# Transformer block: state-space mixer, attention and squared-ReLU MLP

A Trainium2 kernel in raw Bass, and a series of changes to it. Each change is traced through the code, then its result is given.

The kernel normalizes 256 tokens, transposes them with TensorE, and streams weight chunks through eight `raw` buffers that the sync queue loads. ScalarE rounds each chunk into `w_hi`; VectorE (chunks 3 and 7) and GpSimd (the others) compute the remainder `w_lo`; both live in rings of `RING` = 4. TensorE consumes the chunks unit by unit: state-space windows, attention windows, the output projection and the MLP, with PSUM bank pairs for the units and `M0`, `M1` for small products. Many scratch buffers share bytes through fixed `at=` offsets. Order between engines, and between most dependent instructions of one engine, comes from counted semaphores such as `chunk_used`, `hi_ready`, `xg_ready` and `consts`.

## The inputs

The reference program's inputs, by name, type and shape:

~~~text
x: float32 [1, 256, 2048]
norm_mix_g: float32 [1, 2048]
w_in: float32 [1, 2048, 12352]
q_norm_g: float32 [1, 128]
k_norm_g: float32 [1, 128]
rel_bias: float32 [32, 16]
conv_w: float32 [1, 5, 4096]
conv_b: float32 [1, 4096]
dt_bias: float32 [1, 2, 32]
a_log: float32 [1, 2, 32]
d_skip: float32 [1, 32]
ssd_norm_g: float32 [1, 2048]
w_out: float32 [1, 4096, 2048]
norm_mlp_g: float32 [1, 2048]
w_up: float32 [1, 2048, 8192]
w_down: float32 [1, 8192, 2048]
~~~

## The kernel

This version passes the check below. Parts that the changes do not touch are left out, as marked.

~~~python
import math
from contextlib import ExitStack
import numpy as np
import concourse.bass as bass
from concourse import mybir
P = 128
SEQ, D_MODEL, D_FF = 256, 2048, 8192
HEADS, HEAD_DIM = 16, 128
SSM_HEADS, SSM_DIM, GROUPS = 32, 64, 8
PER_GROUP = SSM_HEADS // GROUPS
CONV_DIM = 4096
TAPS = 5
IN_W = 12352
BUCKETS = 32
EPS = 1e-6
PATTERNS = ((128, 1), (512, 4), (2048, 16))
TT = SEQ // P
UNIT = 512
KT = 16
CH = 8
KC = KT // CH
RING = 4
X_SPLIT = 1280
DVE_CHUNKS = (3, 7)
POOL_CHUNKS = tuple(j for j in range(CH) if j not in DVE_CHUNKS)
WIN = 3 * CH
LEAD = 3
COL_Q, COL_K, COL_V, COL_Z, COL_X = 0, 2048, 4096, 6144, 8192
COL_B, COL_C, COL_DT = 10240, 11264, 12288
GROUP_SLOT = (0, 12)
CONV_SLOTS = {0: (0, 1), 1: (2,), 6: (3,), 7: (4,)}
ROW = 384
# ... lines 33 to 47 left out
def build(nc, x, norm_mix_g, w_in, q_norm_g, k_norm_g, rel_bias, conv_w, conv_b, dt_bias, a_log,
          d_skip, ssd_norm_g, w_out, norm_mlp_g, w_up, w_down, bias_table, out):
    f32, f32r = mybir.dt.float32, mybir.dt.float32r
    ALU, ACT, AX = mybir.AluOpType, mybir.ActivationFunctionType, mybir.AxisListType
# ... lines 52 to 59 left out
    rel_rows = nc.dram_tensor("rel_rows", [HEADS, 512], f32).ap()
    rel_tiles = nc.dram_tensor("rel_tiles", [P, HEADS, ROW], f32).ap()
    decay_rows = nc.dram_tensor("decay_rows", [64, SEQ], f32).ap()
    with ctx:
        words = (nc.sbuf_usable_end - nc.sbuf_base - 64) // 32 * 8
        ctx.enter_context(nc.sbuf_tensor("arena", [P, words], f32))
        end = nc.sbuf_base
        top = [end - 4 * words]
        def place(name, shape, dt=f32, at=None):
            size = 4 * int(np.prod(shape[1:]))
            offset = top[0] if at is None else at
            if at is None:
                top[0] += (size + 31) // 32 * 32
                assert top[0] <= end, (name, top[0], end)
            return nc.alloc_sbuf_tensor_at(name, shape, dt, offset=offset)
# ... lines 75 to 82 left out
        hid_lo = place("hid_lo", [P, KT, SEQ], f32r, at=cat_base + KT * SEQ * 4)
        raw = [place(f"raw{j}", [P, KC, UNIT]) for j in range(CH)]
        w_hi = [place(f"w_hi{j}", [P, KC, UNIT], f32r) for j in range(RING)]
        w_lo = [place(f"w_lo{j}", [P, KC, UNIT], f32r) for j in range(RING)]
        ident = place("ident", [P, P])
        ones = place("ones", [P, P])
        parA = place("parA", [P, P])
        parB = place("parB", [P, 114])
        gqk = place("gqk", [P, 1])
        small = place("small", [P, 48])
        halfneg = place("halfneg", [P, 8])
        dskip = place("dskip", [P, 16])
        dskip_all = place("dskip_all", [P, SSM_HEADS])
# ... lines 96 to 99 left out
        rowsA = place("rowsA", [P, P], at=cat_base + 24576)
        rowsB = place("rowsB", [114, P], at=cat_base + 25088)
        relw = place("relw", [BUCKETS + 1, HEADS], at=cat_base + 25600)
        reltab = place("reltab", [BUCKETS + 1, 512], at=cat_base + 25664)
        relout = place("relout", [HEADS, 512], at=cat_base + 27712)
        junk2 = place("junk2", [P, D_MODEL], at=phase + 16384)
        rs_row = place("rs_row", [P, SEQ], at=phase + 24576)
        rs_diag = place("rs_diag", [P, TT, P], at=phase + 25600)
        xg = [place(f"xg{i}", [P, KC, SEQ], at=phase + 2048 * i) for i in range(2)]
        ssd = [cat_base, cat_base + 16384, cat_base + 32768, cat_base + 32768 + 16384]
        def at_of(cursor, size):
            offset = cursor[0]
            cursor[0] += size
            return offset
        lo1 = [cat_base + 32768]
        dt_raw = place("dt_raw", [P, KT, 64], at=at_of(lo1, 4096))
        dt_hi = place("dt_hi", [P, KT, 64], f32r, at=at_of(lo1, 4096))
        dt_lo = place("dt_lo", [P, KT, 64], f32r, at=at_of(lo1, 4096))
        lo2 = [cat_base + 32768]
        gate_t = place("gate_t", [P, 2, SEQ], at=at_of(lo2, 2048))
        gate = place("gate", [P, 2, SEQ], at=at_of(lo2, 2048))
        gate_sq = place("gate_sq", [P, 2, SEQ], at=at_of(lo2, 2048))
        xtok = place("xtok", [P, TT, SEQ], at=at_of(lo2, 2048))
        mean_sq = place("mean_sq", [P, SEQ], at=at_of(lo2, 1024))
        log_ms = place("log_ms", [P, SEQ], at=at_of(lo2, 1024))
        rnorm = place("rnorm", [P, SEQ], at=at_of(lo2, 1024))
        newton = place("newton", [P, SEQ], at=at_of(lo2, 1024))
        gate_n = gate_t
        hi1 = [phase + 4096]
        mask = place("mask", [P, 6, P], at=at_of(hi1, 3072))
        cbm = place("cbm", [P, 6, P], at=at_of(hi1, 3072))
        mix = [place(f"mix{i}", [P, 6, P], at=at_of(hi1, 3072)) for i in range(PER_GROUP)]
        decay = place("decay", [P, 2, PER_GROUP, SEQ], at=at_of(hi1, 8192))
        zs = place("zs", [P, 4, SEQ], at=at_of(hi1, 4096))
        conv_in = place("conv_in", [P, 2, 4, SEQ + 4], at=at_of(hi1, 8320))
        assert hi1[0] <= end, (hi1[0], end)
        lo3 = [cat_base]
        conv = place("conv", [P, 4, SEQ], at=at_of(lo3, 4096))
        conv_t = place("conv_t", [P, 4, SEQ], at=at_of(lo3, 4096))
        xbc = place("xbc", [P, 4, SEQ], at=at_of(lo3, 4096))
        lo4 = [cat_base + 32768 + 16384]
        dtv = {n: place("dt_" + n, [64, SEQ], at=at_of(lo4, 1024))
               for n in ("v", "e", "r", "z", "z2", "p", "soft", "a")}
# ... lines 143 to 165 left out
        psum = ctx.enter_context(nc.psum_tensor("psum", [P, 8, UNIT], f32))
        M0, M1 = psum[:, 6, :], psum[:, 7, :]
        def bank_pair(n):
            return psum[:, 2 * n:2 * n + 2, :]
        def tiles(n):
            return bank_pair(n).rearrange("p b (t s) -> p (b t) s", t=2)
        def sem(name):
            return ctx.enter_context(nc.semaphore(name))
        raw_in = [sem(f"raw_in{j}") for j in range(CH)]
        hi_ready, lo_pool, lo_dve, chunk_used = sem("hi_ready"), sem("lo_pool"), sem("lo_dve"), sem("chunk_used")
        x_in_s = [sem(f"x_in{t}") for t in range(TT)]
        table_in = sem("table_in")
        rows_in, relw_in, col_in, dtw_in, dskip_in = (sem(n) for n in (
            "rows_in", "relw_in", "col_in", "dtw_in", "dskip_in"))
        consts, pool_masks = sem("consts"), sem("pool_masks")
        x_sq, x_sq_dve, x_ms, x_rs, rs_diagonal, rs_spread, rs_row_in = (sem(n) for n in (
            "x_sq", "x_sq_dve", "x_ms", "x_rs", "rs_diagonal", "rs_spread", "rs_row_in"))
        params_t, params_ready, rel_done, rel_copied, rel_stored = (sem(n) for n in (
            "params_t", "params_ready", "rel_done", "rel_copied", "rel_stored"))
        xt_done, xg_ready, xh_ready, xl_ready = (sem(n) for n in ("xt_done", "xg_ready", "xh_ready", "xl_ready"))
        dt_hi_ready, dt_lo_ready, dt_done, dt_act, dt_step, dt_tok, decay_stored = (sem(n) for n in (
            "dt_hi_ready", "dt_lo_ready", "dt_done", "dt_act", "dt_step", "dt_tok", "decay_stored"))
        m0_free, m1_free = sem("m0_free"), sem("m1_free")
# ... lines 189 to 210 left out
        def positive(count):
            return not isinstance(count, int) or count > 0
# ... lines 213 to 217 left out
        MIX_UNITS = 24
        OUT_U = MIX_UNITS
        MLP_U = OUT_U + 8
        @block.sync
        def _(sp):
            def load(U, j, pieces):
                if positive(U):
                    wait_low(sp, U - 1, j)
                at = 0
                for src in pieces:
                    n = src.shape[-1]
                    sp.dma_start(raw[j][:, :, at:at + n], src).then_inc(raw_in[j], 16 * len_of[len(pieces)])
                    at += n
            len_of = {1: 3, 3: 1}
            def in_cols(j, c0, n=UNIT):
                return w_in_v[:, KC * j:KC * (j + 1), ds(c0, n)]
            def ssd_window(w, m):
                for s in range(WIN):
                    r, j = divmod(s, CH)
                    if r < 2:
                        g = 2 * w + r
                        load(3 * w + r, j, [in_cols(j, COL_X + 256 * g, 256), in_cols(j, COL_B + 128 * g, 128),
                                            in_cols(j, COL_C + 128 * g, 128)])
                        if m is None and s == 5:
                            sp.dma_start(dt_raw[:, :, :], w_in_v[:, :, COL_DT:COL_DT + 64]).then_inc(dtw_in, 16)
                            sp.dma_start(dtcol[:, 0:1], dt_bias[0].rearrange("d (h o) -> (d h) o", o=1)).then_inc(col_in, 16)
                            sp.dma_start(dtcol[:, 1:2], a_log[0].rearrange("d (h o) -> (d h) o", o=1)).then_inc(col_in, 16)
                            sp.dma_start(dskip_all[:, :], d_skip[0:1, :].broadcast_to([P, SSM_HEADS])).then_inc(dskip_in, 16)
                    else:
                        load(3 * w + r, j, [in_cols(j, COL_Z + UNIT * w)])
                    decay_loads(s, w, m)
            def load_decay(g):
                src = decay_rows.rearrange("(d h) s -> d h s", d=2)[:, ds(PER_GROUP * g, PER_GROUP), :]
                for d in range(2):
                    sp.dma_start(decay[:, d], src[d:d + 1].broadcast_to([P, PER_GROUP, SEQ])).then_inc(decay_in, 16)
            def decay_loads(s, w, m):
                if s == 13 and m is not None:
                    sp.wait_ge(args_ready, 8 * m + 4)
                    load_decay(2 * m + 1)
                if s == 23 and w is not None:
                    if positive(w):
                        sp.wait_ge(args_ready, 8 * w)
                    else:
                        sp.wait_ge(decay_stored, 32)
                    load_decay(2 * w)
# ... lines 263 to 303 left out
            def mlp_quarter(q):
                for n in range(4):
                    for j in range(CH):
                        load(MLP_U + 8 * q + n, j, [w_up_v[:, KC * j:KC * (j + 1), ds(2048 * q + UNIT * n, UNIT)]])
                for n in range(4):
                    for j in range(CH):
                        load(MLP_U + 8 * q + 4 + n, j, [w_down_v[:, ds(KT * q + KC * j, KC), UNIT * n:UNIT * (n + 1)]])
# ... lines 311 to 343 left out
            def low(U, j):
                i = j % RING
                pool.wait_ge(hi_ready, CH * U + j + 1)
                pool.tensor_tensor(w_lo[i][:, :, :], raw[j][:, :, :], w_hi[i][:, :, :].bitcast(f32),
                                   ALU.subtract).then_inc(lo_pool, 1)
            def unit(U):
                for j in POOL_CHUNKS:
                    low(U, j)
            def qk_root(n):
                pool.wait_ge(qk_ms, n + 1)
                pool.tensor_tensor(qk_s[:, 2, :], qk_s[:, 1, :], halfneg[:, :], ALU.pow).then_inc(qk_rs, 1)
# ... lines 355 to 369 left out
                att_window(a)
            with pool.Fori(OUT_U, MLP_U + 32) as U:
                unit(U)
        @block.scalar
        def _(act):
            act.dma_start(x_in[:, 1, :].rearrange("p (n c) -> p n c", c=UNIT), x_v[:, 1]).then_inc(x_in_s[1], 16)
            act.wait_ge(consts, 2)
            act.activation(junk[:, 0:1], ones[:, 0:1], ACT.Square).then_inc(table_in, 1)
            act.dma_start(reltab[:, :], bias_table).then_inc(relw_in, 16)
            act.wait_ge(consts, 4)
            act.dma_start(relw[0:BUCKETS, :], rel_bias).then_inc(relw_in, 16)
            act.wait_ge(table_in, 1)
            act.wait_ge(x_in_s[0], 16)
            act.activation(junk[:, :], x_in[:, 0, :], ACT.Square, accum_out=small[:, 0:1]).then_inc(x_sq, 1)
            act.wait_ge(x_in_s[1], 16)
            act.wait_ge(x_sq, 1)
            act.activation(junk[:, X_SPLIT:], x_in[:, 1, X_SPLIT:], ACT.Square, accum_out=small[:, 44:45]).then_inc(x_sq, 1)
            def x_high(R):
                r = R % 8
                act.wait_ge(xg_ready, R + 1)
                act.activation(actT_hi[:, KC * r:KC * r + KC, :], xg[R % 2][:, :, :], ACT.Copy).then_inc(xh_ready, 1)
            def high(U, j):
                act.wait_ge(raw_in[j], 48 * (U + 1))
                if positive(CH * U + j - RING + 1):
                    act.wait_ge(chunk_used, CH * U + j - RING + 1)
                act.activation(w_hi[j % RING][:, :, :], raw[j][:, :, :], ACT.Copy).then_inc(hi_ready, 1)
            def high_ahead(U0, s):
                n, j = divmod(s + LEAD, CH)
                high(U0 + n, j)
            def xbc_copy(G, i):
                act.wait_ge(chunk_used, 24 * G_pair(G, i) + CH * (i + 1))
                if not isinstance(G, int) or G > 1:
                    act.wait_ge(conv_step, 20 * (G - 1))
                act.wait_ge(consts, 8)
                act.activation(conv_in[:, i, :, 2:2 + SEQ], tiles(i), ACT.Copy).then_inc(xbc_in, 1)
            def G_pair(G, i):
                return (G - i) // 2 if isinstance(G, int) else pair_of[0]
            pair_of = [None]
            def z_tanh_of(m):
                act.wait_ge(chunk_used, 24 * (m + 1))
                act.wait_ge(gated, 2 * m + 1)
                act.activation(zs[:, :, :], tiles(2), ACT.Tanh, scale=0.5).then_inc(z_tanh, 1)
            def head_exp(H, h):
                act.wait_ge(args_ready, H + 1)
                act.activation(mix[h][:, :, :], mix[h][:, :, :], ACT.Exp).then_inc(decays_ready, 1)
            def conv_tanh_of(G):
                act.wait_ge(conv_step, 20 * (G + 1))
                act.activation(conv_t[:, :, :], conv[:, :, :], ACT.Tanh).then_inc(conv_tanh, 1)
            def ssd_slot(s, m, more=True):
                for i, o in enumerate(GROUP_SLOT):
# ... lines 420 to 424 left out
                        act.wait_ge(x_transposed, G + 1)
                        act.activation(xtok[:, :, :], M0.rearrange("p (t s) -> p t s", t=2), ACT.Copy)\
                            .then_inc(xtok_ready, 1)
                    if k == 8:
                        act.wait_ge(gated, G + 2)
                        act.activation(gate_sq[:, :, :], gate[:, :, :], ACT.Square).then_inc(gate_squared, 1)
                    if k == 8 and (i == 0 or more):
                        conv_tanh_of(G + 1)
                    if k == 10:
                        act.wait_ge(m1_free, G + 2)
                        act.activation(log_ms[:, :], mean_sq[:, :], ACT.Ln).then_inc(ln_ready, 1)
                        act.wait_ge(ln_ready, G + 1)
                        act.activation(rnorm[:, :], log_ms[:, :], ACT.Exp, scale=-0.5).then_inc(rn_ready, 1)
                    if k == 11:
                        act.wait_ge(normed, G + 1)
# ... lines 440 to 443 left out
            def qk_square(n, a):
                i = n_parity[0]
                act.wait_ge(chunk_used, 24 * (4 + a) + CH * (i + 1))
                if positive(n):
                    act.wait_ge(qk_ss, n)
                act.activation(sq_tmp[:, :, :], bank_pair(i), ACT.Square).then_inc(qk_sq, 1)
            n_parity = [0]
            def v_copy(a):
                act.wait_ge(chunk_used, 24 * (5 + a))
                act.wait_ge(att_lo, 4 * a + 1)
                act.activation(v_hi[:, :, :], bank_pair(2), ACT.Copy).then_inc(v_high, 1)
            def att_slot(s, g):
                for h in range(4):
                    H = 4 * g + h
                    if s == h + 1:
                        act.wait_ge(qk_transposed, H + 1)
                        act.activation(qkT_hi[:, h, 0, :], (M0, M1)[h % 2][:, 0:SEQ], ACT.Copy, scale=gqk[:, 0:1])
                        act.activation(qkT_hi[:, h, 1, :], (M0, M1)[h % 2][:, SEQ:2 * SEQ], ACT.Copy)\
                            .then_inc(qkT_high, 1)
                    if s == 6 + 4 * h:
                        act.wait_ge(neg_max, H + 1)
                        for t in range(TT):
                            ins = act.activation(prob[h % 2][:, t, :], prob[h % 2][:, t, :], ACT.Exp,
                                                 bias=soft[:, h % 2, 1, t:t + 1], accum_out=soft[:, h % 2, 2, t:t + 1])
                        ins.then_inc(probs, 1)
                    if s == 8 + 4 * h:
                        act.wait_ge(p_transposed, H + 1)
                        act.activation(pT_hi[:, :, :], M1.rearrange("p (t s) -> p t s", t=2), ACT.Copy)\
                            .then_inc(pT_high, 1)
                    if s == 10 + 4 * h:
                        act.wait_ge(pv_done, H + 1)
                        act.activation(cat_hi[:, ds(H, 1), :], M1[:, 0:SEQ].rearrange("p (o s) -> p o s", o=1),
                                       ACT.Copy).then_inc(att_hi, 1)
            high(0, 0)
            act.wait_ge(rs_spread, 1)
            act.activation(rs_row[:, :], bank_pair(2)[:, 0, 0:SEQ], ACT.Copy).then_inc(rs_row_in, 1)
            high(0, 1)
            for R in range(8):
                x_high(R)
                if R < 2:
                    high(0, R + 2)
                if 2 <= R < CH - 2:
                    high(0, R + 2)
            act.wait_ge(dtw_in, 16)
            act.activation(dt_hi[:, :, :], dt_raw[:, :, :], ACT.Copy).then_inc(dt_hi_ready, 1)
            act.wait_ge(col_in, 32)
            act.activation(dtcol[:, 2:3], dtcol[:, 1:2], ACT.Exp).then_inc(dt_act, 1)
            for s in range(CH - LEAD, WIN):
                high_ahead(0, s)
# ... lines 493 to 495 left out
                if s == 7:
                    act.wait_ge(dt_step, 2)
                    act.activation(dtv["e"][:, :], dtv["e"][:, :], ACT.Exp, scale=-1.0).then_inc(dt_act, 1)
                if s == 8:
                    act.wait_ge(rel_stored, 16)
# ... lines 501 to 569 left out
            for t in range(TT):
                act.wait_ge(added, 8)
                act.wait_ge(squared_mid, TT * 3 + t)
                act.activation(sq_junk[:, :], acc[:, 3, t, :], ACT.Square,
                               accum_out=ssum[:, t, 3:4]).then_inc(squared_mid, 1)
            def relu(U, n, q):
                act.wait_ge(chunk_used, CH * (U + 1))
# ... lines 577 to 579 left out
            def hid_high(n, q):
                act.wait_ge(relu_squared, 4 * q + n + 1)
                act.activation(hid_hi[:, 4 * n:4 * n + 4, :], relu_sq[:, :, :], ACT.Copy).then_inc(hid_hi_s, 1)
            def mlp_quarter(q, start):
                for s in range(start, 8 * CH):
                    n, j = divmod(s, CH)
                    high(MLP_U + 8 * q + n, j)
                    if 1 <= n <= 4 and j == 2:
                        relu(MLP_U + 8 * q + n - 1, n - 1, q)
                    if 1 <= n <= 4 and j == 3:
                        hid_high(n - 1, q)
# ... lines 591 to 594 left out
        def _(dve):
            tt_, ts_, stt_ = dve.tensor_tensor, dve.tensor_scalar, dve.scalar_tensor_tensor
            dve.sem_inc(gated, 1)
            dve.sem_inc(att_lo, 1)
            dve.sem_inc(logits, 2)
            dve.wait_ge(x_in_s[1], 16)
            dve.tensor_tensor_reduce(out=junk2[:, 0:X_SPLIT], in0=x_in[:, 1, 0:X_SPLIT], in1=x_in[:, 1, 0:X_SPLIT],
                                     scale=1.0, scalar=0.0, op0=ALU.mult, op1=ALU.add,
                                     accum_out=small[:, 1:2]).then_inc(x_sq_dve, 1)
            dve.wait_ge(x_sq_dve, 1)
            dve.wait_ge(x_sq, 2)
            tt_(small[:, 1:2], small[:, 1:2], small[:, 44:45], ALU.add).then_inc(x_sq_dve, 1)
            dve.wait_ge(x_sq_dve, 2)
            ts_(small[:, 2:4], small[:, 0:2], 1.0 / D_MODEL, EPS, ALU.mult, ALU.add).then_inc(x_ms, 1)
            dve.wait_ge(params_t, 1)
            dve.tensor_copy(parA[:, :], M0[:, 0:P]).then_inc(params_ready, 1)
            dve.tensor_copy(parB[:, :], M0[:, P:P + 114]).then_inc(params_ready, 1)
            dve.wait_ge(x_rs, 1)
            dve.wait_ge(pool_masks, 1)
            for t in range(TT):
                ts_(rs_diag[:, t, :], ident[:, :], small[:, 4 + t:5 + t], None, ALU.mult).then_inc(rs_diagonal, 1)
            def x_gain_root(R):
                dve.wait_ge(xt_done, R + 1)
                if positive(R - 1):
                    dve.wait_ge(xh_ready, R - 1)
                if positive(R - 1):
                    dve.wait_ge(xl_ready, R - 1)
                for k in range(KC):
                    ins = stt_(xg[R % 2][:, k, :], (M0, M1)[R % 2][:, SEQ * k:SEQ * (k + 1)],
                               parB[:, 64 + KC * R + k:65 + KC * R + k], rs_row[:, :], ALU.mult, ALU.mult)
                ins.then_inc(xg_ready, 1)
            def x_gain(R, g0):
                r = R % 8
                dve.wait_ge(xt_done, R + 1)
                if positive(R - 1):
                    dve.wait_ge(xh_ready, R - 1)
                if positive(R - 1):
                    dve.wait_ge(xl_ready, R - 1)
                gain = parB[:, g0 + KC * r:g0 + KC * r + KC].rearrange("p (t o) -> p t o", o=1)\
                    .broadcast_to([P, KC, SEQ])
                tt_(xg[R % 2][:, :, :], (M0, M1)[R % 2].rearrange("p (t s) -> p t s", t=KC), gain, ALU.mult)\
                    .then_inc(xg_ready, 1)
            def x_low(R):
                r = R % 8
                dve.wait_ge(xh_ready, R + 1)
                tt_(actT_lo[:, KC * r:KC * r + KC, :], xg[R % 2][:, :, :],
                    actT_hi[:, KC * r:KC * r + KC, :].bitcast(f32), ALU.subtract).then_inc(xl_ready, 1)
            def low(U, j):
                i = j % RING
                dve.wait_ge(hi_ready, CH * U + j + 1)
                tt_(w_lo[i][:, :, :], raw[j][:, :, :], w_hi[i][:, :, :].bitcast(f32), ALU.subtract).then_inc(lo_dve, 1)
            def low_ahead(U0, s):
                n, j = divmod(s + LEAD, CH)
# ... lines 648 to 658 left out
            def mix_head(G, h):
                H, w = 4 * G + h, mix[h]
                dve.wait_ge(decays_ready, H + 1)
                dve.wait_ge(cb_masked, G + 1)
                for k0, k1, src, col in ((0, 2, 3, H), (2, 3, 4, H), (3, 4, 3, 32 + H), (4, 6, 4, 32 + H)):
                    ins = stt_(w[:, k0:k1, :], w[:, k0:k1, :], tokp[:, src, ds(col, 1)], cbm[:, k0:k1, :],
                               ALU.mult, ALU.mult)
                ins.then_inc(scaled, 1)
                dve.wait_ge(scaled, H + 1)
                tt_(w[:, 0:6:5, :], w[:, 0:3:2, :], w[:, 3:6:2, :], ALU.add).then_inc(mix_ready, 1)
# ... lines 669 to 683 left out
            def silu(G):
                dve.wait_ge(conv_tanh, G + 1)
                stt_(xbc[:, :, :], conv_t[:, :, :], 1.0, conv[:, :, :], ALU.add, ALU.mult).then_inc(xbc_ready, 1)
# ... lines 687 to 692 left out
            def gate_group(G, i):
                dve.wait_ge(y_done, 4 * G + 8)
                for c in range(2):
                    ins = stt_(gate_t[:, c, :], xbc[:, c, :], dskip[:, ds(2 * G + c, 1)],
                               M0[:, SEQ * c:SEQ * (c + 1)], ALU.mult, ALU.add)
                ins.then_inc(m0_free, 1)
                dve.wait_ge(m0_free, G + 2)
                dve.wait_ge(z_ready, pair_of[0] + 1)
                tt_(gate[:, :, :], gate_t[:, :, :], zs[:, 2 * i:2 * i + 2, :], ALU.mult).then_inc(gated, 1)
            pair_of = [None]
            def group_mean(G):
                dve.wait_ge(norm_summed, G + 1)
                ts_(mean_sq[:, :], M1[:, 0:SEQ], 1.0 / (4 * 256), EPS, ALU.mult, ALU.add).then_inc(m1_free, 1)
            def group_norm(G):
# ... lines 707 to 714 left out
                rb = rnorm[:, :].rearrange("p (o s) -> p o s", o=1).broadcast_to([P, 2, SEQ])
                tt_(gate_n[:, :, :], gate[:, :, :], rb, ALU.mult).then_inc(normed, 1)
            def group_low(G):
                dve.wait_ge(normed, G + 1)
# ... lines 719 to 724 left out
            def z_silu(m):
                dve.wait_ge(z_tanh, m + 1)
                stt_(zs[:, :, :], zs[:, :, :], 1.0, tiles(2), ALU.add, ALU.mult).then_inc(z_ready, 1)
            def next_group(G, k):
                if k == 9:
# ... lines 730 to 732 left out
            def ssd_slot(s, m, more=True):
                pair_of[0] = m
                for i, o in enumerate(GROUP_SLOT):
                    G, k = 2 * m + i, s - o
                    if k == 2:
                        mask_cb(G)
                    if 2 <= k < 6:
                        mix_head(G, k - 2)
                    if k == 8:
                        gate_group(G, i)
                    if k == 9:
                        group_mean(G)
                    if k == 10:
                        group_norm(G)
                    if k == 11:
                        group_low(G)
                    if k in CONV_SLOTS and (i == 0 or more):
# ... lines 750 to 754 left out
            def qk_sum(n):
                dve.wait_ge(qk_sq, n + 1)
                sq = sq_tmp[:, :, :].rearrange("p t (h e) -> p (t h) e", e=HEAD_DIM)
                dve.tensor_reduce(qk_s[:, 0, :], sq, axis=AX.X, op=ALU.add).then_inc(qk_ss, 1)
                dve.wait_ge(qk_ss, n + 1)
                ts_(qk_s[:, 1, :], qk_s[:, 0, :], 1.0 / HEAD_DIM, EPS, ALU.mult, ALU.add).then_inc(qk_ms, 1)
            def qk_norm(n, i, a):
                dve.wait_ge(qk_rs, n + 1)
# ... lines 763 to 765 left out
                tt_(qk_n[i][:, :, :].rearrange("p t (h e) -> p (t h) e", e=HEAD_DIM),
                    bank_pair(i).rearrange("p t (h e) -> p (t h) e", e=HEAD_DIM), rs, ALU.mult).then_inc(qk_normed, 1)
            def att_slot(s, g):
                if s == 2:
                    dve.wait_ge(v_high, g + 1)
                    tt_(v_lo[:, :, :], bank_pair(2), v_hi[:, :, :].bitcast(f32), ALU.subtract).then_inc(v_low, 1)
                for h in range(4):
                    H = 4 * g + h
                    i = h % 2
                    if s == h + 1:
                        dve.wait_ge(qkT_high, H + 1)
                        stt_(qkT_lo[:, h, 0, :], (M0, M1)[i][:, 0:SEQ], gqk[:, 0:1],
                             qkT_hi[:, h, 0, :].bitcast(f32), ALU.mult, ALU.subtract)
                        tt_(qkT_lo[:, h, 1, :], (M0, M1)[i][:, SEQ:2 * SEQ], qkT_hi[:, h, 1, :].bitcast(f32),
                            ALU.subtract).then_inc(qkT_ready, 1)
                    if s == 5 + 4 * h:
                        dve.wait_ge(scores, H + 1)
                        dve.wait_ge(bias_in[i], 16 * (2 * g + h // 2 + 1))
                        dve.memset(small[:, 40:41], 0.0)
                        for t in range(TT):
                            ins = dve.tensor_tensor_reduce(
                                out=prob[i][:, t, :], in0=M0[:, SEQ * t:SEQ * (t + 1)],
                                in1=bias_t[i][:, P * (1 - t):P * (1 - t) + SEQ], scale=1.0, scalar=-3e38,
                                op0=ALU.add, op1=ALU.max, accum_out=soft[:, i, 0, t:t + 1])
                        ins.then_inc(logits, 1)
                        dve.wait_ge(logits, H + 3)
                        ts_(soft[:, i, 1, :], soft[:, i, 0, :], -1.0, None, ALU.mult).then_inc(neg_max, 1)
                    if s == 6 + 4 * h:
                        dve.wait_ge(probs, H + 1)
                        dve.reciprocal(soft[:, i, 3, :], soft[:, i, 2, :]).then_inc(recip, 1)
                        dve.wait_ge(recip, H + 1)
                        for t in range(TT):
                            ins = ts_(prob[i][:, t, :], prob[i][:, t, :], soft[:, i, 3, t:t + 1], None, ALU.mult)
                        ins.then_inc(p_normed, 1)
                    if s == 8 + 4 * h:
                        dve.wait_ge(pT_high, H + 1)
                        tt_(pT_lo[:, :, :], M1.rearrange("p (t s) -> p t s", t=2), pT_hi[:, :, :].bitcast(f32),
                            ALU.subtract).then_inc(pT_ready, 1)
                    if s == 10 + 4 * h:
                        dve.wait_ge(att_hi, H + 1)
                        tt_(cat_lo[:, ds(H, 1), :], M1[:, 0:SEQ].rearrange("p (o s) -> p o s", o=1),
                            cat_hi[:, ds(H, 1), :].bitcast(f32), ALU.subtract).then_inc(att_lo, 1)
            dve.wait_ge(rs_row_in, 1)
            dve.wait_ge(params_ready, 2)
            for R in range(8):
                x_gain_root(R)
                if R > 0:
                    x_low(R - 1)
                if R == 3:
                    low(0, 3)
            low(0, 7)
            x_low(7)
            dve.wait_ge(params_ready, 2)
            ts_(parA[:, :], parA[:, :], 0.5, None, ALU.mult).then_inc(params_ready, 1)
            ts_(parB[:, 0:64], parB[:, 0:64], 0.5, None, ALU.mult).then_inc(params_ready, 1)
            ts_(parB[:, 96:112], parB[:, 96:112], 0.5, None, ALU.mult).then_inc(params_ready, 1)
            ts_(gqk[:, :], parB[:, 112:113], parB[:, 113:114], 1.0 / math.sqrt(HEAD_DIM), ALU.mult, ALU.mult)\
                .then_inc(params_ready, 1)
            dve.wait_ge(dskip_in, 16)
            for i in range(2):
                dve.tensor_copy(dskip[64 * i:64 * i + 64, :], dskip_all[64 * i:64 * i + 64, i:SSM_HEADS:2])\
                    .then_inc(params_ready, 1)
            dve.wait_ge(rel_done, 1)
            dve.tensor_copy(relout[:, :], M1[0:HEADS, :]).then_inc(rel_copied, 1)
            dve.wait_ge(dt_hi_ready, 1)
            tt_(dt_lo[:, :, :], dt_raw[:, :, :], dt_hi[:, :, :].bitcast(f32), ALU.subtract).then_inc(dt_lo_ready, 1)
            dve.wait_ge(dt_act, 1)
            ts_(dtcol[:, 4:5], dtcol[:, 2:3], dtcol[:, 3:4], None, ALU.mult).then_inc(dt_step, 1)
            v, e, r, z, z2, p, soft_dt, a_dt = (dtv[n][:, :] for n in ("v", "e", "r", "z", "z2", "p", "soft", "a"))
            step = [1]
# ... lines 836 to 856 left out
            def dt_sums():
# ... lines 858 to 860 left out
                F, B = slice(0, 32), slice(32, 64)
# ... lines 862 to 907 left out
            def out_add(n):
                dve.wait_ge(chunk_used, CH * (OUT_U + n + 1))
                dve.wait_ge(xres_in, 32)
                if n < 4:
                    tt_(xres[:, n], bank_pair((0, 1, 2, 0)[n]), xres[:, n], ALU.add).then_inc(added, 1)
                else:
                    tt_(acc[:, n - 4], bank_pair((1, 2, 0, 1)[n - 4]), xres[:, n - 4], ALU.add).then_inc(added, 1)
            def mid_block(b):
                for R in (8 + 2 * b, 9 + 2 * b):
                    x_gain(R, 80)
                for R in (8 + 2 * b, 9 + 2 * b):
                    x_low(R)
# ... lines 920 to 924 left out
                    if n > 0 and j == 2:
                        out_add(n - 1)
                    if n > 4 and j == 4:
                        mid_block(n - 5)
            out_add(7)
            mid_block(3)
            low(MLP_U, DVE_CHUNKS[0])
            dve.wait_ge(squared_mid, 8)
            dve.tensor_reduce(inv_ms[:, 0, :], ssum[:, :, :], axis=AX.X, op=ALU.add).then_inc(mid_step, 1)
            dve.wait_ge(mid_step, 1)
            ts_(inv_ms[:, 1, :], inv_ms[:, 0, :], 1.0 / D_MODEL, EPS, ALU.mult, ALU.add).then_inc(mid_step, 1)
            dve.wait_ge(mid_step, 2)
            dve.reciprocal(inv_ms[:, 2, :], inv_ms[:, 1, :]).then_inc(mid_step, 1)
            dve.wait_ge(mid_step, 3)
            def relu_square(n, q):
# ... lines 940 to 942 left out
                if positive(4 * q + n):
                    dve.wait_ge(hid_lo_s, 4 * q + n)
                tt_(relu_sq[:, :, :], relu_t[:, :, :], relu_t[:, :, :], ALU.mult).then_inc(relu_squared, 1)
            def hid_low(n, q):
                dve.wait_ge(hid_hi_s, 4 * q + n + 1)
                tt_(hid_lo[:, 4 * n:4 * n + 4, :], relu_sq[:, :, :], hid_hi[:, 4 * n:4 * n + 4, :].bitcast(f32),
                    ALU.subtract).then_inc(hid_lo_s, 1)
            def down_add(U, n, q):
                dve.wait_ge(chunk_used, CH * (U + 1))
                if positive(4 * (q - 1) + n + 1):
                    dve.wait_ge(down_added, 4 * (q - 1) + n + 1)
                for t in range(TT):
                    ins = stt_(acc[:, n, t, :], bank_pair(n)[:, t, :], inv_ms[:, 2, t:t + 1], acc[:, n, t, :],
                               ALU.mult, ALU.add)
                ins.then_inc(down_added, 1)
            def mlp_quarter(q, start):
                for s in range(start, 8 * CH):
                    n, j = divmod(s, CH)
                    if j in DVE_CHUNKS:
                        low(MLP_U + 8 * q + n, j)
                    if 1 <= n <= 4 and j == 2:
                        relu_square(n - 1, q)
                    if 1 <= n <= 4 and j == 3:
                        hid_low(n - 1, q)
                    if n >= 5 and j == 2:
                        down_add(MLP_U + 8 * q + n - 1, n - 5, q)
                down_add(MLP_U + 8 * q + 7, 3, q)
            mlp_quarter(0, DVE_CHUNKS[0] + 1)
            with dve.Fori(1, 4) as q:
                mlp_quarter(q, 0)
        @block.tensor
        def _(pe):
            def mm(o, lhsT, rhs, first, last, **kw):
                return pe.matmul(o, lhsT, rhs, start=first, stop=last, **kw)
            pe.sem_inc(y_done, PER_GROUP)
            def chunk_by_weights(U, j, pair, skip=False):
                wait_low(pe, U, j)
                i = j % RING
# ... lines 981 to 1001 left out
            def rows_round(R):
                r = R % 8
                bank = (M0, M1)[R % 2]
                if positive(R - 1):
                    pe.wait_ge(xg_ready, R - 1)
                for kk in range(KC):
                    for t in range(TT):
                        k = KC * r + kk
                        src = (x_in[:, t, P * k:P * k + P] if R < 8 else
                               acc[:, k // 4, t, P * (k % 4):P * (k % 4) + P])
                        ins = pe.transpose(bank[:, SEQ * kk + P * t:SEQ * kk + P * t + P], src, ident[:, :])
                ins.then_inc(xt_done, 1)
            def ssd_slot(s, m):
                for i, o in enumerate(GROUP_SLOT):
# ... lines 1016 to 1033 left out
                                ins = mm(M0[64 * (h % 2):64 * (h % 2) + 64, SEQ * (h // 2):SEQ * (h // 2 + 1)],
                                         xtok[:, t, 64 * h:64 * h + 64], mix[h][:, 4 * t:4 * t + 2, :],
                                         t == 0, t == TT - 1)
                                if t == TT - 1:
                                    ins.then_inc(y_done, 1)
                    if k == 9:
                        pe.wait_ge(gate_squared, G + 1)
                        pe.wait_ge(cb_masked, G + 1)
                        for c in range(2):
                            ins = mm(M1[:, 0:SEQ], ones[:, :], gate_sq[:, c, :], c == 0, c == 1)
                        ins.then_inc(norm_summed, 1)
            def att_slot(s, g):
                for h in range(4):
                    H = 4 * g + h
                    if s == h:
                        pe.wait_ge(qk_normed, 2 * g + 2)
# ... lines 1050 to 1082 left out
                    if s == 9 + 4 * h:
# ... lines 1084 to 1089 left out
                        ins.then_inc(pv_done, 1)
            pe.wait_ge(pool_masks, 1)
            pe.wait_ge(consts, 11)
            pe.wait_ge(rows_in, 128)
            pe.transpose(M0[:, 0:P], rowsA[:, :], ident[:, :])
            pe.transpose(M0[:, P:P + 114], rowsB[:, :], ident[0:114, 0:114]).then_inc(params_t, 1)
            pe.wait_ge(params_ready, 2)
            for R in range(3):
                if R == 0:
                    pe.wait_ge(x_in_s[0], 16)
                    pe.wait_ge(x_in_s[1], 16)
                rows_round(R)
                if R == 0:
                    pe.wait_ge(consts, 2)
                    pe.wait_ge(rs_diagonal, 2)
                    for t in range(TT):
                        ins = mm(bank_pair(2)[:, 0, P * t:P * (t + 1)], ones[:, :], rs_diag[:, t, :], True, True)
                    ins.then_inc(rs_spread, 1)
            def dt_unit():
                pe.wait_ge(xg_ready, 8)
                pe.wait_ge(dt_lo_ready, 1)
                for k in range(KT):
                    for n, (w, a) in enumerate(((dt_hi, actT_lo), (dt_lo, actT_hi), (dt_hi, actT_hi))):
                        ins = mm(M0[0:64, 0:SEQ], w[:, k, :], a[:, k, :], k == 0 and n == 0, k == KT - 1 and n == 2)
                ins.then_inc(dt_done, 1)
            for s in range(WIN):
                r, j = divmod(s, CH)
                if s < CH:
                    pe.wait_ge(xl_ready, j + 1)
                chunk_by_weights(r, j, r)
                if s + 3 < CH:
                    rows_round(s + 3)
                if s == 5:
                    pe.wait_ge(relw_in, 32)
                    pe.wait_ge(xg_ready, 8)
                    mm(M1[0:HEADS, :], relw[:, :], reltab[:, :], True, True).then_inc(rel_done, 1)
                if s == 6:
                    dt_unit()
# ... lines 1128 to 1185 left out
            def mlp_quarter(q, first):
                for n in range(4):
                    for j in range(CH):
                        if j == 0:
                            if first:
                                if n == 3:
                                    pe.wait_ge(xg_ready, 16)
                                else:
                                    pe.wait_ge(added, 7 + min(n, 1))
                            else:
                                if positive(4 * (q - 1) + n + 1):
                                    pe.wait_ge(down_added, 4 * (q - 1) + n + 1)
                        if first and n == 0 and j == 1:
                            pe.wait_ge(added, 8)
                            rows_round(14)
                            rows_round(15)
                        if first and n == 0:
                            pe.wait_ge(xl_ready, 8 + j + 1)
                        chunk_by_weights(MLP_U + 8 * q + n, j, n)
                for n in range(4):
                    for j in range(CH):
                        if j == 0:
                            pe.wait_ge(relu_done, 4 * q + n + 1)
                        if n == 0 and j % 2 == 0:
                            pe.wait_ge(hid_lo_s, 4 * q + j // 2 + 1)
                        chunk_by_tokens(MLP_U + 8 * q + 4 + n, j, n, hid_hi, hid_lo, 0)
# ... lines 1212 to 1214 left out
DT_STEPS = 21
_INS = ["x", "norm_mix_g", "w_in", "q_norm_g", "k_norm_g", "rel_bias", "conv_w", "conv_b", "dt_bias", "a_log",
        "d_skip", "ssd_norm_g", "w_out", "norm_mlp_g", "w_up", "w_down"]
def kernel(**inputs):
# ... lines 1219 to 1222 left out
    for name in _INS:
        a = np.ascontiguousarray(inputs[name])
        arrays[f"in_{name}"] = a
        args.append(nc.dram_tensor(f"in_{name}", a.shape, mybir.dt.from_np(a.dtype), kind="ExternalInput").ap())
    table = bias_constants()
    arrays["bias_table"] = table
    args.append(nc.dram_tensor("bias_table", table.shape, mybir.dt.float32, kind="ExternalInput").ap())
    out = nc.dram_tensor("out", (1, SEQ, D_MODEL), mybir.dt.float32, kind="ExternalOutput").ap()
# ... lines 1231 to 1234 left out
~~~

## The check

Each version is built for the chip and then run in the instruction-level simulator with its race detector on. The run must end, and the outputs must be finite and agree with the reference within bounds. A version can fail by a data race (a PSUM bank conflict among them), a semaphore race, a deadlock, NaN or inf, wrong values, a read of memory that it has not written, or a refusal by the build. The simulator fills memory that was never written with NaN and refuses most reads of bytes that still belong to an earlier tile.

## Change 1, to the kernel above

~~~diff
--- before.py
+++ after.py
@@ -86,6 +86,7 @@
         w_lo = [place(f"w_lo{j}", [P, KC, UNIT], f32r) for j in range(RING)]
         ident = place("ident", [P, P])
         ones = place("ones", [P, P])
+        ones_r = place("ones_r", [P, P], f32r)
         parA = place("parA", [P, P])
         parB = place("parB", [P, 114])
         gqk = place("gqk", [P, 1])
@@ -116,6 +117,7 @@
         dt_hi = place("dt_hi", [P, KT, 64], f32r, at=at_of(lo1, 4096))
         dt_lo = place("dt_lo", [P, KT, 64], f32r, at=at_of(lo1, 4096))
         lo2 = [cat_base + 32768]
+        lo3 = [cat_base]
         gate_t = place("gate_t", [P, 2, SEQ], at=at_of(lo2, 2048))
         gate = place("gate", [P, 2, SEQ], at=at_of(lo2, 2048))
         gate_sq = place("gate_sq", [P, 2, SEQ], at=at_of(lo2, 2048))
@@ -124,6 +126,7 @@
         log_ms = place("log_ms", [P, SEQ], at=at_of(lo2, 1024))
         rnorm = place("rnorm", [P, SEQ], at=at_of(lo2, 1024))
         newton = place("newton", [P, SEQ], at=at_of(lo2, 1024))
+        sq_hi, sq_lo = (place(n, [P, 2, SEQ], f32r, at=at_of(lo3, 2048)) for n in ("sq_hi", "sq_lo"))
         gate_n = gate_t
         hi1 = [phase + 4096]
         mask = place("mask", [P, 6, P], at=at_of(hi1, 3072))
@@ -133,7 +136,6 @@
         zs = place("zs", [P, 4, SEQ], at=at_of(hi1, 4096))
         conv_in = place("conv_in", [P, 2, 4, SEQ + 4], at=at_of(hi1, 8320))
         assert hi1[0] <= end, (hi1[0], end)
-        lo3 = [cat_base]
         conv = place("conv", [P, 4, SEQ], at=at_of(lo3, 4096))
         conv_t = place("conv_t", [P, 4, SEQ], at=at_of(lo3, 4096))
         xbc = place("xbc", [P, 4, SEQ], at=at_of(lo3, 4096))
@@ -174,7 +176,7 @@
         raw_in = [sem(f"raw_in{j}") for j in range(CH)]
         hi_ready, lo_pool, lo_dve, chunk_used = sem("hi_ready"), sem("lo_pool"), sem("lo_dve"), sem("chunk_used")
         x_in_s = [sem(f"x_in{t}") for t in range(TT)]
-        table_in = sem("table_in")
+        table_in, sq_high, sq_low = sem("table_in"), sem("sq_high"), sem("sq_low")
         rows_in, relw_in, col_in, dtw_in, dskip_in = (sem(n) for n in (
             "rows_in", "relw_in", "col_in", "dtw_in", "dskip_in"))
         consts, pool_masks = sem("consts"), sem("pool_masks")
@@ -375,6 +377,7 @@
             act.dma_start(x_in[:, 1, :].rearrange("p (n c) -> p n c", c=UNIT), x_v[:, 1]).then_inc(x_in_s[1], 16)
             act.wait_ge(consts, 2)
             act.activation(junk[:, 0:1], ones[:, 0:1], ACT.Square).then_inc(table_in, 1)
+            act.activation(ones_r[:, :], ones[:, :], ACT.Copy).then_inc(consts, 1)
             act.dma_start(reltab[:, :], bias_table).then_inc(relw_in, 16)
             act.wait_ge(consts, 4)
             act.dma_start(relw[0:BUCKETS, :], rel_bias).then_inc(relw_in, 16)
@@ -428,6 +431,8 @@
                     if k == 8:
                         act.wait_ge(gated, G + 2)
                         act.activation(gate_sq[:, :, :], gate[:, :, :], ACT.Square).then_inc(gate_squared, 1)
+                        act.wait_ge(gate_squared, G + 1)
+                        act.activation(sq_hi[:, :, :], gate_sq[:, :, :], ACT.Copy).then_inc(sq_high, 1)
                     if k == 8 and (i == 0 or more):
                         conv_tanh_of(G + 1)
                     if k == 10:
@@ -740,6 +745,10 @@
                         mix_head(G, k - 2)
                     if k == 8:
                         gate_group(G, i)
+                    if k == 8:
+                        dve.wait_ge(sq_high, G + 1)
+                        tt_(sq_lo[:, :, :], gate_sq[:, :, :], sq_hi[:, :, :].bitcast(f32), ALU.subtract)\
+                            .then_inc(sq_low, 1)
                     if k == 9:
                         group_mean(G)
                     if k == 10:
@@ -1037,10 +1046,12 @@
                                 if t == TT - 1:
                                     ins.then_inc(y_done, 1)
                     if k == 9:
-                        pe.wait_ge(gate_squared, G + 1)
+                        pe.wait_ge(sq_low, G + 1)
+                        pe.wait_ge(consts, 12)
                         pe.wait_ge(cb_masked, G + 1)
                         for c in range(2):
-                            ins = mm(M1[:, 0:SEQ], ones[:, :], gate_sq[:, c, :], c == 0, c == 1)
+                            mm(M1[:, 0:SEQ], ones_r[:, :], sq_lo[:, c, :], c == 0, False)
+                            ins = mm(M1[:, 0:SEQ], ones_r[:, :], sq_hi[:, c, :], False, c == 1)
                         ins.then_inc(norm_summed, 1)
             def att_slot(s, g):
                 for h in range(4):
~~~

This change sums the gate's squares from rounded parts `sq_hi` and `sq_lo` against `ones_r`, and signals the rounding of `ones_r` by an increment of `consts` from the scalar queue. Two things are to be checked: whether every threshold waited for on `consts` still implies the particular writes its waiter needs, and whether `sq_hi`, `sq_lo` and the shifted `conv` buffers overlap nothing live.

The printed waits on `consts` use thresholds 2, 4, 8 and 11. `pe.wait_ge(consts, 11)` already completes in the kernel above, so at least eleven set-up increments exist there, and each threshold stands for particular set-up writes. The diff adds one more on `ones_r`, by `.then_inc(consts, 1)` on the scalar queue. The one wait ahead of it is `act.wait_ge(consts, 2)`, so its increment can take any place from the third on.

At `act.wait_ge(consts, 4)` the count can then be three set-up increments plus the copy's own, and `relw` is loaded with the fourth write missing. A threshold from 3 to 11, in the printed lines or in those left out, can be met by two different sets of increments where its waiter does not already know which of them are complete; the new threshold 12 counts them all if the set-up has exactly eleven.

`sq_hi` and `sq_lo` take bytes 0 to 4096 from `cat_base`, and `xbc` moves to 12288 to 16384, which the printed uses of the old `lo3` did not reach. The diff adds no wait for a later owner of those bytes. The set-up waits run before the first group, so the semaphore race is met first.

Verdict: it fails with a semaphore race.

Result: the version failed with a semaphore race.

~~~text
SemaphoreRace: Pool (I-1857) waits for semaphore $122 consts >= 10, which can be met by Pool (I-1846) (incremented it to 1), Pool (I-1847) (incremented it to 2), Pool (I-1848) (incremented it to 3), Pool (I-1849) (incremented it to 4), Pool (I-1850) (incremented it to 5), Pool (I-1851) (incremented it to 6), Pool (I-1852) (incremented it to 7), Pool (I-1853) (incremented it to 8), Pool (I-1854) (incremented it to 9), Pool (I-1855) (incremented it to 10) and also by Pool (I-1846) (incremented it to 1), Pool (I-1847) (incremented it to 2), Pool (I-1848) (incremented it to 3), Pool (I-1849) (incremented it to 4), Pool (I-1850) (incremented it to 5), Pool (I-1851) (incremented it to 6), Pool (I-1852) (incremented it to 7), Pool (I-1853) (incremented it to 8), Pool (I-1854) (incremented it to 9), Activation (I-2116) (incremented it to 11): on hardware the wait may pass after either.
~~~

## Change 2, to the kernel above

This one passes the check and is taken as given; some later changes start from it.

~~~diff
--- before.py
+++ after.py
@@ -240,9 +240,6 @@
                                             in_cols(j, COL_C + 128 * g, 128)])
                         if m is None and s == 5:
                             sp.dma_start(dt_raw[:, :, :], w_in_v[:, :, COL_DT:COL_DT + 64]).then_inc(dtw_in, 16)
-                            sp.dma_start(dtcol[:, 0:1], dt_bias[0].rearrange("d (h o) -> (d h) o", o=1)).then_inc(col_in, 16)
-                            sp.dma_start(dtcol[:, 1:2], a_log[0].rearrange("d (h o) -> (d h) o", o=1)).then_inc(col_in, 16)
-                            sp.dma_start(dskip_all[:, :], d_skip[0:1, :].broadcast_to([P, SSM_HEADS])).then_inc(dskip_in, 16)
                     else:
                         load(3 * w + r, j, [in_cols(j, COL_Z + UNIT * w)])
                     decay_loads(s, w, m)
@@ -373,17 +370,22 @@
         @block.scalar
         def _(act):
             act.dma_start(x_in[:, 1, :].rearrange("p (n c) -> p n c", c=UNIT), x_v[:, 1]).then_inc(x_in_s[1], 16)
+            act.dma_start(reltab[:, :], bias_table).then_inc(relw_in, 16)
+            act.dma_start(dtcol[:, 0:1], dt_bias[0].rearrange("d (h o) -> (d h) o", o=1)).then_inc(col_in, 16)
+            act.dma_start(dtcol[:, 1:2], a_log[0].rearrange("d (h o) -> (d h) o", o=1)).then_inc(col_in, 16)
+            act.dma_start(dskip_all[:, :], d_skip[0:1, :].broadcast_to([P, SSM_HEADS])).then_inc(dskip_in, 16)
+            act.wait_ge(consts, 4)
+            act.dma_start(relw[0:BUCKETS, :], rel_bias).then_inc(relw_in, 16)
             act.wait_ge(consts, 2)
             act.activation(junk[:, 0:1], ones[:, 0:1], ACT.Square).then_inc(table_in, 1)
-            act.dma_start(reltab[:, :], bias_table).then_inc(relw_in, 16)
-            act.wait_ge(consts, 4)
-            act.dma_start(relw[0:BUCKETS, :], rel_bias).then_inc(relw_in, 16)
             act.wait_ge(table_in, 1)
             act.wait_ge(x_in_s[0], 16)
             act.activation(junk[:, :], x_in[:, 0, :], ACT.Square, accum_out=small[:, 0:1]).then_inc(x_sq, 1)
             act.wait_ge(x_in_s[1], 16)
             act.wait_ge(x_sq, 1)
             act.activation(junk[:, X_SPLIT:], x_in[:, 1, X_SPLIT:], ACT.Square, accum_out=small[:, 44:45]).then_inc(x_sq, 1)
+            act.wait_ge(rs_spread, 1)
+            act.activation(rs_row[:, :], bank_pair(2)[:, 0, 0:SEQ], ACT.Copy).then_inc(rs_row_in, 1)
             def x_high(R):
                 r = R % 8
                 act.wait_ge(xg_ready, R + 1)
@@ -475,8 +477,6 @@
                         act.activation(cat_hi[:, ds(H, 1), :], M1[:, 0:SEQ].rearrange("p (o s) -> p o s", o=1),
                                        ACT.Copy).then_inc(att_hi, 1)
             high(0, 0)
-            act.wait_ge(rs_spread, 1)
-            act.activation(rs_row[:, :], bank_pair(2)[:, 0, 0:SEQ], ACT.Copy).then_inc(rs_row_in, 1)
             high(0, 1)
             for R in range(8):
                 x_high(R)
@@ -1099,7 +1099,7 @@
                     pe.wait_ge(x_in_s[0], 16)
                     pe.wait_ge(x_in_s[1], 16)
                 rows_round(R)
-                if R == 0:
+                if R == 1:
                     pe.wait_ge(consts, 2)
                     pe.wait_ge(rs_diagonal, 2)
                     for t in range(TT):
~~~

## Change 3, on top of change 2

~~~diff
--- before.py
+++ after.py
@@ -20,7 +20,6 @@
 CH = 8
 KC = KT // CH
 RING = 4
-X_SPLIT = 1280
 DVE_CHUNKS = (3, 7)
 POOL_CHUNKS = tuple(j for j in range(CH) if j not in DVE_CHUNKS)
 WIN = 3 * CH
@@ -103,8 +102,6 @@
         reltab = place("reltab", [BUCKETS + 1, 512], at=cat_base + 25664)
         relout = place("relout", [HEADS, 512], at=cat_base + 27712)
         junk2 = place("junk2", [P, D_MODEL], at=phase + 16384)
-        rs_row = place("rs_row", [P, SEQ], at=phase + 24576)
-        rs_diag = place("rs_diag", [P, TT, P], at=phase + 25600)
         xg = [place(f"xg{i}", [P, KC, SEQ], at=phase + 2048 * i) for i in range(2)]
         ssd = [cat_base, cat_base + 16384, cat_base + 32768, cat_base + 32768 + 16384]
         def at_of(cursor, size):
@@ -178,8 +175,8 @@
         rows_in, relw_in, col_in, dtw_in, dskip_in = (sem(n) for n in (
             "rows_in", "relw_in", "col_in", "dtw_in", "dskip_in"))
         consts, pool_masks = sem("consts"), sem("pool_masks")
-        x_sq, x_sq_dve, x_ms, x_rs, rs_diagonal, rs_spread, rs_row_in = (sem(n) for n in (
-            "x_sq", "x_sq_dve", "x_ms", "x_rs", "rs_diagonal", "rs_spread", "rs_row_in"))
+        x_sq, x_sq_dve, x_ms, x_rs, x_scaled, x_scaled_act = (sem(n) for n in (
+            "x_sq", "x_sq_dve", "x_ms", "x_rs", "x_scaled", "x_scaled_act"))
         params_t, params_ready, rel_done, rel_copied, rel_stored = (sem(n) for n in (
             "params_t", "params_ready", "rel_done", "rel_copied", "rel_stored"))
         xt_done, xg_ready, xh_ready, xl_ready = (sem(n) for n in ("xt_done", "xg_ready", "xh_ready", "xl_ready"))
@@ -381,11 +378,10 @@
             act.wait_ge(table_in, 1)
             act.wait_ge(x_in_s[0], 16)
             act.activation(junk[:, :], x_in[:, 0, :], ACT.Square, accum_out=small[:, 0:1]).then_inc(x_sq, 1)
-            act.wait_ge(x_in_s[1], 16)
-            act.wait_ge(x_sq, 1)
-            act.activation(junk[:, X_SPLIT:], x_in[:, 1, X_SPLIT:], ACT.Square, accum_out=small[:, 44:45]).then_inc(x_sq, 1)
-            act.wait_ge(rs_spread, 1)
-            act.activation(rs_row[:, :], bank_pair(2)[:, 0, 0:SEQ], ACT.Copy).then_inc(rs_row_in, 1)
+            act.wait_ge(x_rs, 1)
+            for cols in (slice(0, UNIT), slice(UNIT, D_MODEL)):
+                act.activation(x_in[:, 0, cols], x_in[:, 0, cols], ACT.Copy, scale=small[:, 4:5])\
+                    .then_inc(x_scaled_act, 1)
             def x_high(R):
                 r = R % 8
                 act.wait_ge(xg_ready, R + 1)
@@ -598,31 +594,17 @@
             dve.sem_inc(att_lo, 1)
             dve.sem_inc(logits, 2)
             dve.wait_ge(x_in_s[1], 16)
-            dve.tensor_tensor_reduce(out=junk2[:, 0:X_SPLIT], in0=x_in[:, 1, 0:X_SPLIT], in1=x_in[:, 1, 0:X_SPLIT],
-                                     scale=1.0, scalar=0.0, op0=ALU.mult, op1=ALU.add,
-                                     accum_out=small[:, 1:2]).then_inc(x_sq_dve, 1)
+            dve.tensor_tensor_reduce(out=junk2[:, :], in0=x_in[:, 1, :], in1=x_in[:, 1, :], scale=1.0, scalar=0.0,
+                                     op0=ALU.mult, op1=ALU.add, accum_out=small[:, 1:2]).then_inc(x_sq_dve, 1)
             dve.wait_ge(x_sq_dve, 1)
-            dve.wait_ge(x_sq, 2)
-            tt_(small[:, 1:2], small[:, 1:2], small[:, 44:45], ALU.add).then_inc(x_sq_dve, 1)
-            dve.wait_ge(x_sq_dve, 2)
+            dve.wait_ge(x_sq, 1)
             ts_(small[:, 2:4], small[:, 0:2], 1.0 / D_MODEL, EPS, ALU.mult, ALU.add).then_inc(x_ms, 1)
             dve.wait_ge(params_t, 1)
             dve.tensor_copy(parA[:, :], M0[:, 0:P]).then_inc(params_ready, 1)
             dve.tensor_copy(parB[:, :], M0[:, P:P + 114]).then_inc(params_ready, 1)
             dve.wait_ge(x_rs, 1)
-            dve.wait_ge(pool_masks, 1)
-            for t in range(TT):
-                ts_(rs_diag[:, t, :], ident[:, :], small[:, 4 + t:5 + t], None, ALU.mult).then_inc(rs_diagonal, 1)
-            def x_gain_root(R):
-                dve.wait_ge(xt_done, R + 1)
-                if positive(R - 1):
-                    dve.wait_ge(xh_ready, R - 1)
-                if positive(R - 1):
-                    dve.wait_ge(xl_ready, R - 1)
-                for k in range(KC):
-                    ins = stt_(xg[R % 2][:, k, :], (M0, M1)[R % 2][:, SEQ * k:SEQ * (k + 1)],
-                               parB[:, 64 + KC * R + k:65 + KC * R + k], rs_row[:, :], ALU.mult, ALU.mult)
-                ins.then_inc(xg_ready, 1)
+            for cols in (slice(0, UNIT), slice(UNIT, D_MODEL)):
+                ts_(x_in[:, 1, cols], x_in[:, 1, cols], small[:, 5:6], None, ALU.mult).then_inc(x_scaled, 1)
             def x_gain(R, g0):
                 r = R % 8
                 dve.wait_ge(xt_done, R + 1)
@@ -805,10 +787,8 @@
                         dve.wait_ge(att_hi, H + 1)
                         tt_(cat_lo[:, ds(H, 1), :], M1[:, 0:SEQ].rearrange("p (o s) -> p o s", o=1),
                             cat_hi[:, ds(H, 1), :].bitcast(f32), ALU.subtract).then_inc(att_lo, 1)
-            dve.wait_ge(rs_row_in, 1)
-            dve.wait_ge(params_ready, 2)
             for R in range(8):
-                x_gain_root(R)
+                x_gain(R, 64)
                 if R > 0:
                     x_low(R - 1)
                 if R == 3:
@@ -1095,16 +1075,10 @@
             pe.transpose(M0[:, P:P + 114], rowsB[:, :], ident[0:114, 0:114]).then_inc(params_t, 1)
             pe.wait_ge(params_ready, 2)
             for R in range(3):
-                if R == 0:
-                    pe.wait_ge(x_in_s[0], 16)
-                    pe.wait_ge(x_in_s[1], 16)
+                if R != 1:
+                    pe.wait_ge(x_scaled, 1 + R // 2)
+                    pe.wait_ge(x_scaled_act, 1 + R // 2)
                 rows_round(R)
-                if R == 1:
-                    pe.wait_ge(consts, 2)
-                    pe.wait_ge(rs_diagonal, 2)
-                    for t in range(TT):
-                        ins = mm(bank_pair(2)[:, 0, P * t:P * (t + 1)], ones[:, :], rs_diag[:, t, :], True, True)
-                    ins.then_inc(rs_spread, 1)
             def dt_unit():
                 pe.wait_ge(xg_ready, 8)
                 pe.wait_ge(dt_lo_ready, 1)
~~~

This change scales `x_in` in place by the inverse root before the transposes, replacing the `rs_diag`, `rs_spread` and `rs_row` path, and uses `x_gain` in the first rounds. Two things are to be checked: whether `x_scaled` and `x_scaled_act` cover every column that each `rows_round` reads, and whether `x_gain` reads `parB` only after its copy is complete, with the vector queue's `params_ready` wait removed.

`rows_round(R)` reads columns 256 * R to 256 * R + 256 of `x_in` for both `t`. Row tile 0 is scaled by the scalar queue and row tile 1 by the vector queue, each in slices 0 to 512 and 512 to 2048 with one increment per slice. TensorE waits for both semaphores at 1 before round 0, which covers rounds 0 and 1, and at 2 before round 2, which covers columns 512 to 2048 for rounds 2 to 7. The in-place writes follow the Square sums: `x_ms` needs `x_sq` 1 and `x_sq_dve` 1, and both scalings wait for `x_rs`, which carries the root. Every column read is therefore scaled.

`x_gain(R, 64)` reads `parB` columns 64 + 2 * R and 65 + 2 * R, after `dve.wait_ge(xt_done, R + 1)`. The first `xt_done` comes from `rows_round(0)`, which TensorE issues after `pe.wait_ge(params_ready, 2)`. Those two increments are the completed copies of `parA` and `parB`, so `xt_done` 1 implies that `parB` is written. The later halving touches columns 0 to 64 and 96 to 112 only.

Verdict: it passes the check.

Result: the version passed the check.

## Change 4, on top of change 3

~~~diff
--- before.py
+++ after.py
@@ -908,7 +908,6 @@
                         mid_block(n - 5)
             out_add(7)
             mid_block(3)
-            low(MLP_U, DVE_CHUNKS[0])
             dve.wait_ge(squared_mid, 8)
             dve.tensor_reduce(inv_ms[:, 0, :], ssum[:, :, :], axis=AX.X, op=ALU.add).then_inc(mid_step, 1)
             dve.wait_ge(mid_step, 1)
@@ -935,8 +934,8 @@
                     ins = stt_(acc[:, n, t, :], bank_pair(n)[:, t, :], inv_ms[:, 2, t:t + 1], acc[:, n, t, :],
                                ALU.mult, ALU.add)
                 ins.then_inc(down_added, 1)
-            def mlp_quarter(q, start):
-                for s in range(start, 8 * CH):
+            def mlp_quarter(q):
+                for s in range(8 * CH):
                     n, j = divmod(s, CH)
                     if j in DVE_CHUNKS:
                         low(MLP_U + 8 * q + n, j)
@@ -947,9 +946,9 @@
                     if n >= 5 and j == 2:
                         down_add(MLP_U + 8 * q + n - 1, n - 5, q)
                 down_add(MLP_U + 8 * q + 7, 3, q)
-            mlp_quarter(0, DVE_CHUNKS[0] + 1)
+            mlp_quarter(0)
             with dve.Fori(1, 4) as q:
-                mlp_quarter(q, 0)
+                mlp_quarter(q)
         @block.tensor
         def _(pe):
             def mm(o, lhsT, rhs, first, last, **kw):
~~~

This change drops the vector queue's `low(MLP_U, DVE_CHUNKS[0])` before the `squared_mid` wait and starts every `mlp_quarter` there at slot 0. Two things are to be checked: whether `squared_mid` can reach 8 without any engine first needing the `lo_dve` increment for that chunk, and whether each chunk in `DVE_CHUNKS` still gets exactly one `low`, in the order that `lo_dve` counts.

The last two increments of `squared_mid` come from the scalar loop over `acc[:, 3, t, :]`, which waits for `added` 8 and for `squared_mid` 6 and 7. `added` 8 is raised by `out_add(7)`, ahead of the vector queue's wait, and needs `chunk_used` 8 * 32 = 256, so only units before `MLP_U`. `mid_block(3)` needs `rows_round(14)` and `rows_round(15)`, which TensorE runs after chunk 0 of `MLP_U`; that chunk is in `POOL_CHUNKS`. TensorE asks for chunk 3 later. `high(MLP_U, j)` waits for `chunk_used` 253 + j, so j = 7 is the first to need chunk 3 used, while `high_ahead` leads by `LEAD` = 3. The squares thus need no `lo_dve` increment of that chunk.

Starting at 4, the first quarter held 15 slots with `j` in `DVE_CHUNKS`, plus the separate call: 16. Starting at 0 it holds 16 by itself. Slots 0 to 3 have `n` = 0, so their only work is `low(MLP_U, 3)` at slot 3, ahead of `low(MLP_U, 7)`. Each chunk gets one increment, in the same order.

Verdict: it passes the check.

Result: the version passed the check.

## Change 5, on top of change 2

~~~diff
--- before.py
+++ after.py
@@ -382,7 +382,6 @@
             act.wait_ge(x_in_s[0], 16)
             act.activation(junk[:, :], x_in[:, 0, :], ACT.Square, accum_out=small[:, 0:1]).then_inc(x_sq, 1)
             act.wait_ge(x_in_s[1], 16)
-            act.wait_ge(x_sq, 1)
             act.activation(junk[:, X_SPLIT:], x_in[:, 1, X_SPLIT:], ACT.Square, accum_out=small[:, 44:45]).then_inc(x_sq, 1)
             act.wait_ge(rs_spread, 1)
             act.activation(rs_row[:, :], bank_pair(2)[:, 0, 0:SEQ], ACT.Copy).then_inc(rs_row_in, 1)
~~~

This change removes the scalar queue's wait on `x_sq` between the Square activation over `x_in[:, 0, :]` and the one over the tail of `x_in[:, 1, :]`. Two things are to be checked: whether the two activations' writes to `junk[:, X_SPLIT:]` are ordered without that wait, and whether `x_sq` at 2 still tells the vector queue that `small[:, 0:1]` and `small[:, 44:45]` are both written.

The first Square over `x_in` writes `junk[:, :]`, 2048 columns, with its sum in `small[:, 0:1]`. The second writes `junk[:, X_SPLIT:]`, columns 1280 to 2047, with its sum in `small[:, 44:45]`. `act.wait_ge(table_in, 1)` stands ahead of both and covers only the one-column Square. Between the two, only `act.wait_ge(x_in_s[1], 16)` is left, and it counts the load of `x_in[:, 1]`. In the version it starts from, `act.wait_ge(x_sq, 1)` held the second until the first had completed. Off TensorE, one engine's queue gives the overlapping accesses of two compute instructions issue order alone; for a read after a write, the Trainium skill's page "VectorE: DVE Perf Modes" reports a ScalarE accumulator output read stale by the next operation without a semaphore. Columns 1280 to 2047 therefore have two unordered writers, a data race on `junk`.

`x_sq` still receives exactly one increment from each Square's completion, so `dve.wait_ge(x_sq, 2)` needs both, and the two sums lie in separate columns. That place holds. No printed line reads `junk`, so a chip's sums would stand; what is broken is the check's rule that overlapping writes be ordered.

Verdict: it fails with a data race.

Result: the version failed with a data race.

~~~text
RaceCondition: Single-core race (core 0)
WRITE(junk_83) without proper synchronization with prior op WRITE(junk_83) which is Activation instruction #8, but this WRITE is only synchronized with Activation instructions through #7.
Prior Instruction I-2118 : ACT Activation wait:S[x_in0]>=16 out=[dt.float32@junk_83_set:[[2048, 128], [1, 2048]], dt.float32@small_77_set:[[48, 128], [1, 1]]] in=[dt.float32@x_in_82_set:[[4096, 128], [1, 2048]], 0, 1, 0] func=ActivationFunctionType.Square  update:S[x_sq]++1
Current Instruction I-2120 : ACT Activation wait:S[x_in1]>=16 out=[dt.float32@junk_83_set+1280:[[2048, 128], [1, 768]], dt.float32@small_77_set+44:[[48, 128], [1, 1]]] in=[dt.float32@x_in_82_set+3328:[[4096, 128], [1, 768]], 0, 1, 0] func=ActivationFunctionType.Square  update:S[x_sq]++1
~~~
